# A change to a kernel

A Trainium2 kernel in raw Bass. Each change is traced through the code before it is run; then its result is given, and at the end why.

## The inputs

From the reference program:

~~~python
D_MODEL = 1024
BATCH = 1
SEQ = 256
DEPTH = 2
DEC_BATCH = 8
DEC_SEQ = 16
PAST_LEN = 512
CHUNK = 64
QBLK = 128
N_MIXERS = 2
N_MLA = (DEPTH + 1) // 2
N_RET = DEPTH // 2
MLA_HEADS = D_MODEL // 128
QK_NOPE = 128
QK_ROPE = 64
V_HEAD = 128
Q_LORA = 3 * D_MODEL // 8
KV_LORA = D_MODEL // 4
MLA_SCALE = (QK_NOPE + QK_ROPE) ** -0.5
RET_HEADS = 4
RET_DK = D_MODEL // RET_HEADS
RET_DV = 2 * D_MODEL // RET_HEADS
FFN_DIM = 256 * ((8 * D_MODEL // 3 + 255) // 256)
EPS = 1e-6
ROPE_THETA = 10000.0
kernel_name = 'mla_retention_macaron_stream_step'
_drawn_inputs = setup_inputs
def setup_inputs(seed: int = 0) -> dict:
    key = jax.random.key(seed)
    ks = iter(jax.random.split(key, 40))
    D, F = D_MODEL, FFN_DIM
    def nrm(shape, scale=1.0):
        return jax.random.normal(next(ks), shape, jnp.float32) * scale
    def gain(shape):
        return 1.0 + 0.01 * jax.random.normal(next(ks), shape, jnp.float32)
    return {
        'x_prompt': nrm((BATCH, SEQ, D)),
        'x_sample': nrm((DEC_BATCH, DEC_SEQ, D)),
        'cache_ckv': nrm((N_MLA, DEC_BATCH, PAST_LEN, KV_LORA)),
        'cache_kpe': nrm((N_MLA, DEC_BATCH, PAST_LEN, QK_ROPE)),
        'state_ret': nrm((N_RET, DEC_BATCH, RET_HEADS, RET_DK, RET_DV)),
        'norm_ffn1': gain((DEPTH, D)),
        'w_ffn1_gate': nrm((DEPTH, D, F), D ** -0.5),
        'w_ffn1_up': nrm((DEPTH, D, F), D ** -0.5),
        'w_ffn1_down': nrm((DEPTH, F, D), F ** -0.5),
        'norm_mix': gain((DEPTH, D)),
        'w_dq': nrm((N_MLA, D, Q_LORA), D ** -0.5),
        'q_norm': gain((N_MLA, Q_LORA)),
        'w_uq': nrm((N_MLA, Q_LORA, MLA_HEADS * (QK_NOPE + QK_ROPE)), Q_LORA ** -0.5),
        'w_dkv': nrm((N_MLA, D, KV_LORA + QK_ROPE), D ** -0.5),
        'kv_norm': gain((N_MLA, KV_LORA)),
        'w_uk': nrm((N_MLA, KV_LORA, MLA_HEADS, QK_NOPE), KV_LORA ** -0.5),
        'w_uv': nrm((N_MLA, KV_LORA, MLA_HEADS, V_HEAD), KV_LORA ** -0.5),
        'w_o_mla': nrm((N_MLA, MLA_HEADS * V_HEAD, D), (MLA_HEADS * V_HEAD) ** -0.5),
        'w_ret_in': nrm((N_RET, D, 2 * RET_HEADS * RET_DK + 2 * RET_HEADS * RET_DV), D ** -0.5),
        'ret_gn': gain((N_RET, RET_HEADS * RET_DV)),
        'w_ret_out': nrm((N_RET, RET_HEADS * RET_DV, D), (RET_HEADS * RET_DV) ** -0.5),
        'norm_ffn2': gain((DEPTH, D)),
        'w_ffn2_gate': nrm((DEPTH, D, F), D ** -0.5),
        'w_ffn2_up': nrm((DEPTH, D, F), D ** -0.5),
        'w_ffn2_down': nrm((DEPTH, F, D), F ** -0.5),
        'norm_final': gain((D,)),
    }
def setup_inputs(seed=0):
    import zlib
    import numpy as np
    out = dict(_drawn_inputs(seed))
    spreads = {}
    factors = {'norm_ffn1': 6.905,
     'norm_mix': 3.635,
     'q_norm': 8.0,
     'kv_norm': 5.83,
     'ret_gn': 64.0,
     'norm_ffn2': 21.911,
     'norm_final': 31.365}
    for name, (base, spread) in spreads.items():
        noise = np.random.default_rng([zlib.crc32(name.encode()), seed]).standard_normal(out[name].shape)
        drawn = base * np.exp(spread * noise) if base else spread * noise
        out[name] = jnp.asarray(drawn.astype(out[name].dtype))
    for name, factor in factors.items():
        out[name] = (out[name] * factor).astype(out[name].dtype)
    return out
~~~

## The kernel

This version passes the check below. Parts that the changes do not touch are left out, as marked.

~~~python
from contextlib import ExitStack
import concourse.bass as bass
import numpy as np
from concourse import mybir
from concourse.alu_op_type import AluOpType as ALU
F32 = mybir.dt.float32
F32R = mybir.dt.float32r
ACT = mybir.ActivationFunctionType
AX = mybir.AxisListType
P = 128
D_MODEL, SEQ, DEPTH, DEC_BATCH, DEC_SEQ, PAST_LEN = 1024, 256, 2, 8, 16, 512
CHUNK, QBLK = 64, 128
MLA_HEADS, NOPE, ROPE, Q_LORA, KV_LORA = D_MODEL // 128, 128, 64, 3 * D_MODEL // 8, D_MODEL // 4
MLA_SCALE = (NOPE + ROPE) ** -0.5
RET_HEADS = 4
RET_DK, RET_DV = D_MODEL // RET_HEADS, 2 * D_MODEL // RET_HEADS
FFN_DIM = 256 * ((8 * D_MODEL // 3 + 255) // 256)
EPS = 1e-6
ROPE_THETA = 10000.0
T = SEQ + DEC_BATCH * DEC_SEQ
TT = T // P
KD = D_MODEL // P
KF = FFN_DIM // P
KQ = Q_LORA // P
KV = KV_LORA // P
SLOT = 2 * KD * P
UQ = 2 * (NOPE + ROPE)
HALF = KF // 2
GAINS = [("norm_ffn1", 0), ("norm_mix", 0), ("norm_ffn2", 0), ("norm_ffn1", 1), ("norm_mix", 1), ("norm_ffn2", 1),
         ("norm_final", None), ("q_norm", 0), ("kv_norm", 0), ("ret_gn", 0)]
FINAL_GAIN = 3 * DEPTH * KD
Q_GAIN = FINAL_GAIN + KD
KV_GAIN = Q_GAIN + KQ
# ... lines 34 to 40 stand in the diff
        def sb(name, shape, dt=F32, where=ctx):
            return where.enter_context(nc.sbuf_tensor(name, shape, dt))
        def tile(t, i, n=T):
            flat = t[:, :, :].rearrange("p k n -> p (k n)")
            return flat[:, i * n:(i + 1) * n] if isinstance(i, int) else flat[:, bass.ds(i * n, n)]
        def gain(i):
            return gains[:, i:i + 1] if isinstance(i, int) else gains[:, bass.ds(i, 1)]
        sems = {}
        def sem(name):
            if name not in sems:
                sems[name] = ctx.enter_context(nc.semaphore(name))
            return sems[name]
        X = sb("X", [P, KD, T])
        XH = sb("XH", [P, KD, T], F32R)
        XL = sb("XL", [P, KD, T], F32R)
        RAW = sb("RAW", [P, 2, SLOT])
        WH = sb("WH", [P, 2, SLOT], F32R)
        WL = sb("WL", [P, 2, SLOT], F32R)
        gains = sb("gains", [P, NG])
        ident = sb("ident", [P, P])
        ones = sb("ones", [P, P])
        rsb = sb("rsb", [P, T + TT])
        var = sb("var", [P, T + TT])
        sq = sb("sq", [P, 2, T])
        acc = sb("acc", [P, T])
        bank = [ctx.enter_context(nc.psum_tensor(f"bank{i}", [P, 512], F32)) for i in range(8)]
        gate_ps, up_ps, down_ps, norm_ps, misc_ps = bank[0:2], bank[2:4], bank[4:6], bank[6], bank[7]
        with ExitStack() as r:
            AH = sb("AH", [P, KF, T], F32R, r)
            AL = sb("AL", [P, KF, T], F32R, r)
# ... lines 71 to 83 stand in the diff
            if not (isinstance(c, int) and c < 2):
                sp.wait_ge(lo_done, c - 1)
            for (lo, hi), src in pieces:
                dst = RAW[:, s, lo:hi].rearrange("p (k n) -> p k n", n=src.shape[2])
                sp.dma_start(dst, src).then_inc(raw_in[s], 16)
        def cuts(s, width):
            if width != KQ * UQ:
# ... lines 91 to 95 left out
        def split_hi(act, c, s, turn, width):
            act.wait_ge(raw_in[s], 32 * turn + 32)
            if not (isinstance(c, int) and c < 2):
                act.wait_ge(multiplied, c - 1)
            for dst, src in cuts(s, width):
                ins = act.activation(dst(WH), src, ACT.Copy)
            ins.then_inc(hi_done, 1)
        def split_lo(dve, c, s, width):
            dve.wait_ge(hi_done, c + 1)
            for dst, src in cuts(s, width):
                ins = dve.tensor_tensor(dst(WL), src, dst(WH).bitcast(F32), ALU.subtract)
            ins.then_inc(lo_done, 1)
        def product(pe, ps, w, k, xh, xl, first, last):
            wh, wl = w(WH, k), w(WL, k)
            pe.matmul(ps, wh, xh, start=first, stop=False)
            pe.matmul(ps, wh, xl, start=False, stop=False)
            return pe.matmul(ps, wl, xh, start=False, stop=last)
        def norm_tile_act(act, s, m, g, base=0, xh=XH):
            act.wait_ge(sem(f"x_ready{s}"), m + (base + 1))
            act.activation(tile(xh, m), tile(X, m), ACT.Copy, scale=g).then_inc(sem("xh"), 1)
        def norm_tile_dve(dve, s, m, g, xh=XH, xl=XL):
# ... lines 117 to 126 stand in the diff
                pool.wait_ge(sem("sq"), m + (KD - 1) * s)
                pool.tensor_tensor(acc[:, :], acc[:, :], sq[:, 0, :], ALU.add).then_inc(sem("acc"), 1)
        def square_act(act, s, m):
            if m >= 3:
                act.wait_ge(sem("acc"), KD * s + m - 1)
            act.activation(sq[:, m % 2, :] if m else acc[:, :], X[:, m, :], ACT.Square).then_inc(sem("sq" if m else "acc"), 1)
        def norm_adds_pool(pool, s):
            for m in range(1, KD):
                pool.wait_ge(sem("sq"), (KD - 1) * s + m)
                pool.wait_ge(sem("acc"), KD * s + m)
                pool.tensor_tensor(acc[:, :], acc[:, :], sq[:, m % 2, :], ALU.add).then_inc(sem("acc"), 1)
        def norm_sum_pe(pe, s, columns=slice(0, T + TT)):
            pe.wait_ge(sem("acc"), KD * (s + 1))
            for t in range(TT):
                mm = pe.matmul(norm_ps[:, T + t:T + t + 1], acc[:, t * P:(t + 1) * P], ones[:, 0:1], start=True, stop=True)
            if columns.start < T:
                mm = pe.matmul(norm_ps[:, 0:T], ones[:, :], acc[:, :], start=True, stop=True)
            mm.then_inc(sem("sum_done"), 1)
        def norm_root_dve(dve, s, columns=slice(0, T + TT)):
            dve.wait_ge(sem("sum_done"), s + 1)
            dve.tensor_scalar(var[:, columns], norm_ps[:, columns], 1.0 / D_MODEL, EPS, ALU.mult, ALU.add)\
               .then_inc(sem("var_done"), 1)
            dve.wait_ge(sem("var_done"), 2 * s + 1)
            dve.reciprocal(var[:, columns], var[:, columns]).then_inc(sem("var_done"), 1)
# ... lines 151 to 227 stand in the diff
                self.next_widths = next_widths
                self.n0 = f * KF
                self.gate_done, self.scaled = sem("gate_done"), sem("gate_scaled")
                self.silu_done, self.act_done = sem("silu_done"), sem("act_done")
                self.ah_done, self.al_done, self.silu_scaled = sem("ah_done"), sem("al_done"), sem("silu_scaled")
                self.x_ready = sem(f"x_ready{s + 1}")
            def slot(self, c):
                return c % 2
            def load_gate(self, sp, i, j):
                cols = bass.ds((2 * i + j) * P, P)
# ... lines 238 to 244 stand in the diff
                with sp.Fori(0, KD) as m:
                    for j in (0, 1):
                        c = self.c1 + j + 2 * m
                        k0, k1 = j * HALF, j * HALF + HALF // 2
                        cols = bass.ds(m * P, P)
# ... lines 250 to 262 stand in the diff
                                return W[:, s, at:at + P]
                            if first and j == 0 and part == 0:
                                for k in range(KD):
                                    pe.wait_ge(sem("xh"), KD * self.s + k + 1)
                                    pe.matmul(ps[:, 0:T], w(WH, k), self.xh[:, k, :], start=(k == 0), stop=False)
                                for k in range(KD):
                                    pe.matmul(ps[:, 0:T], w(WL, k), self.xh[:, k, :], start=False, stop=False)
                                for k in range(KD):
                                    pe.wait_ge(sem("xl"), KD * self.s + k + 1)
# ... lines 272 to 285 stand in the diff
                        for j in (0, 1):
                            s = (self.c1 + j) % 2
                            pe.wait_ge(lo_done, self.c1 + j + 2 * mm_ + 4 * i + 1)
                            if j == 0 and not first:
                                pe.wait_ge(self.x_ready, 2 * i + (mm_ - 1))
                            def w(W, k):
                                return W[:, s, k * P:(k + 1) * P]
                            for k in range(HALF):
                                kk = j * HALF + k
                                if first and mm_ == 0:
                                    pe.wait_ge(self.al_done, self.n0 + kk + 1)
# ... lines 297 to 304 stand in the diff
            def act(self, act):
                def gate_pair(i, widths):
                    for j in (0, 1):
                        n = 2 * i + j
                        act.wait_ge(self.scaled, n + (self.n0 + 1))
                        act.activation(si[:, j, :], gs[:, j, :], ACT.Silu).then_inc(self.silu_done, 1)
# ... lines 311 to 317 stand in the diff
                    if width:
                        split_hi(act, self.c1 + 2 + j + 2 * m, (self.c1 + j) % 2, (self.c1 + j) // 2 + 1 + m, width)
# ... lines 320 to 332 stand in the diff
                    split(m, 1, HALF * P)
                    normalise(m)
                split(KD - 1, 0, self.next_widths[0])
                normalise(KD - 1)
                split(KD - 1, 1, self.next_widths[1])
                norm_root_act(act, self.s + 1)
            def dve(self, dve):
                def gate_pair(i, widths):
                    for j in (0, 1):
                        n, c = 2 * i + j, self.c0 + j + 2 * i
                        dve.wait_ge(self.gate_done, n + (self.n0 + 1))
                        if isinstance(i, int) and i == 0 and j == 0:
                            dve.wait_ge(sem("rs"), self.s + 1)
                        dve.tensor_tensor(gs[:, j, :], gate_ps[j][:, 0:T], rsb[:, 0:T], ALU.mult).then_inc(self.scaled, 1)
                        dve.wait_ge(self.silu_scaled, n + (self.n0 + 1))
                        dve.wait_ge(multiplied, c + 1)
                        dve.tensor_tensor(au[:, j, :], up_ps[j][:, 0:T], si[:, j, :], ALU.mult).then_inc(self.act_done, 1)
                        split_lo(dve, c + 2, (self.c0 + j) % 2, widths[j])
# ... lines 351 to 357 stand in the diff
                    c = self.c1 + 2 * m
                    if widths[0]:
                        split_lo(dve, c + 2, self.c1 % 2, widths[0])
                    dve.wait_ge(multiplied, c + 2)
                    return c
                def down_pair(i, widths):
                    for q in (0, 1):
                        m = 2 * i + q
                        c = down(m, widths[q])
                        dve.scalar_tensor_tensor(tile(X, m), down_ps[q][:, 0:T], 0.5, tile(X, m), ALU.mult, ALU.add)\
                           .then_inc(self.x_ready, 1)
                        last = isinstance(m, int) and m == KD - 1
# ... lines 370 to 377 left out
                    down_pair(i, (w, w))
                down_pair(KD // 2 - 1, (w, self.next_widths))
                if not self.last:
                    norm_root_dve(dve, self.s + 1)
            def pool(self, pool):
                pool.wait_ge(sem("rs"), self.s + 1)
                with pool.Fori(0, KF // 2) as i:
# ... lines 385 to 426 stand in the diff
        HQ = MLA_HEADS * DEC_SEQ
        PAST, NEW = slice(0, PAST_LEN), slice(PAST_LEN, PAST_LEN + P)
        LR = KV_LORA + ROPE
        HP = PAST_LEN // 2
        KW = HP + DEC_SEQ
        CACHE_ORDER = tuple(range(0, NC, 2)) + tuple(range(1, NC, 2))
        MASK_ROW = (ROPE, ROPE + 32)
# ... lines 434 to 475 left out
        class Mla:
# ... lines 477 to 487 left out
            def sp(self, sp):
# ... lines 489 to 492 left out
                first, second = (0, KD * P), (KD * P, 2 * KD * P)
# ... lines 494 to 502 left out
                sp.dma_start(wuk[:, :, :], a["w_uk"][0].rearrange("(k p) h n -> p k (h n)", p=P)).then_inc(sem("wuk_in"), 16)
                sp.dma_start(wuv[:, :, :], a["w_uv"][0].rearrange("(k p) h n -> p k (h n)", p=P)).then_inc(sem("wuv_in"), 16)
# ... lines 505 to 508 left out
            def sp_attention(self, sp):
                sp.wait_ge(multiplied, self.c0 + 7)
                sp.wait_ge(sem("m_rope"), 3 + 3 * 4)
                for b in range(DEC_BATCH):
                    if b == NCB:
                        for t in range(TT):
                            sp.wait_ge(sem("m_tok"), t + 1)
                            for o, n, lo, hi in (("ckv", KV_LORA, 0, KV_LORA), ("kpe", ROPE, KV_LORA, LR)):
                                if t < SEQ // P:
                                    dst = out[f"new_{o}_prompt"][0, 0, t * P:(t + 1) * P, :]
                                else:
                                    dst = out[f"new_{o}_sample"][0].rearrange("b s d -> (b s) d")
                                sp.dma_start(dst, tok[:, t, lo:hi]).then_inc(sem("stored"), 16)
# ... lines 522 to 524 left out
                                 a["cache_ckv"][0, b].rearrange("(p k) d -> p k d", k=NC)).then_inc(sem(f"cc_in{b % NCB}"), 16)
                    sp.dma_start(cp[:, b % NCB, :, :],
                                 a["cache_kpe"][0, b].rearrange("(p k) d -> p k d", k=NC)).then_inc(sem(f"cc_in{b % NCB}"), 16)
            def pe(self, pe):
                c0 = self.c0
                def projection(q, k_tiles, xh, xl, at, ready, before_last=None):
                    s = (c0 + q) % 2
                    pe.wait_ge(lo_done, c0 + q + 1)
                    banks = (gate_ps[q % 2], up_ps[q % 2])
                    for part, ps in enumerate(banks):
# ... lines 535 to 540 left out
                                pe.wait_ge(sem("xl"), KD * self.s + k + 1)
                            mm = product(pe, ps[:, 0:T], w, k, xh[:, k, :], xl[:, k, :], k == 0, k == k_tiles - 1)
                        mm.then_inc(multiplied if part else sem("m_part0"), 1)
# ... lines 544 to 547 left out
                def q_sum():
                    pe.wait_ge(sem("m_acc_q"), KQ)
                    pe.matmul(norm_ps[:, 0:T], ones[:, :], acc_q[:, :], start=True, stop=True).then_inc(sem("m_ssq"), 1)
                pe.wait_ge(sem("m_proj"), 2)
                projection(2, KD, XH, XL, two, False, q_sum)
                for g in range(4):
                    q, s = 3 + g, (c0 + 3 + g) % 2
                    pe.wait_ge(lo_done, c0 + q + 1)
                    for part in range(3):
# ... lines 557 to 561 left out
                        if part == 1 and g == 0:
                            pe.wait_ge(sem("m_acc_kv"), KV)
                            pe.wait_ge(sem("m_var_q"), 1)
                            pe.matmul(norm_ps[:, 0:T], ones[:, :], acc_kv[:, :], start=True, stop=True).then_inc(sem("m_sskv"), 1)
# ... lines 566 to 569 left out
                        mm.then_inc(multiplied if part == 2 else sem("m_part0"), 1)
                self.pe_prompt(pe)
                self.pe_sample(pe)
                for g in range(KD // 2):
                    q = 7 + g
                    pe.wait_ge(lo_done, c0 + q + 1)
                    s = (c0 + q) % 2
                    if g >= 2:
                        pe.wait_ge(sem(f"x_ready{self.s + 1}"), 2 * g - 2)
                    for part, ps in enumerate((gate_ps[g % 2], up_ps[g % 2])):
                        def w(W, k):
                            return two(W[:, s, :], part, k)
                        for k in range(KD):
                            if g == 0 and part == 0:
                                pe.wait_ge(sem("m_ol"), MLA_HEADS + k // 4 + 1)
                            mm = product(pe, ps[:, 0:T], w, k, XH[:, k, :], XL[:, k, :], k == 0, k == KD - 1)
                        mm.then_inc(multiplied if part else sem("m_o_part0"), 1)
            def proj_before(self, g, part):
                if g == 0:
                    return (3, 4, 1)[part]
                if g == 1:
# ... lines 591 to 596 stand in the diff
                    pe.wait_ge(sem("m_proj"), taken)
                    for e in range(2):
                        for t in range(KV):
                            h = 2 * i + e
                            mm = pe.transpose(ps[:, (e * KV + t) * P:(e * KV + t + 1) * P],
                                              wuk[:, t, h * P:(h + 1) * P], ident[:, :])
                    mm.then_inc(sem("m_wukT"), 1)
# ... lines 604 to 606 left out
                for i, ps in enumerate((down_ps[0], down_ps[1], norm_ps, misc_ps)):
                    kt_, half = i // 2, i % 2
# ... lines 609 to 612 left out
                for t in range(TT):
# ... lines 614 to 621 left out
                    pe.transpose(ps[:, KV_LORA:KV_LORA + P], kpT[:, t * P:(t + 1) * P], ident[:, :]).then_inc(sem("m_tok_turned"), 1)
# ... lines 623 to 631 left out
                def scores(h):
# ... lines 633 to 638 left out
                    at = 0
# ... lines 640 to 654 left out
                def mix(h):
# ... lines 656 to 661 left out
                    at = 0
# ... lines 663 to 776 left out
            def act(self, act):
# ... lines 778 to 824 left out
                for i in range(MLA_HEADS + 3):
# ... lines 826 to 847 left out
                    if 0 <= h < MLA_HEADS:
# ... lines 849 to 851 left out
                        at = 0
                        for blk in range(NP):
                            n = (blk + 1) * QBLK
                            act.activation(pr[:, h % 2, at:at + n], up_ps[h % 2][:, at:at + n], ACT.Exp,
                                           bias=stat[:, h % 2, 2 + blk:3 + blk], scale=MLA_SCALE,
# ... lines 857 to 884 left out
                act.wait_ge(sem("stored"), 16 * 2 * TT)
# ... lines 886 to 896 left out
            def dve(self, dve):
                c0 = self.c0
                dve.wait_ge(sem("rs"), self.s + 1)
# ... lines 900 to 927 left out
                for g in range(4):
                    q = 3 + g
                    for part in range(3):
# ... lines 931 to 934 left out
                        dst = qn[:, 2 * g + part, :] if part < 2 else pe_raw[:, :]
# ... lines 936 to 958 left out
                for i in range(MLA_HEADS + 3):
# ... lines 960 to 967 left out
                    if 0 <= h < MLA_HEADS:
                        dve.wait_ge(sem("m_scores"), h + 1)
                        at = 0
# ... lines 971 to 981 left out
                        at = 0
# ... lines 983 to 1021 left out
                            dve.wait_ge(sem("stored"), 16 * 2 * TT)
# ... lines 1023 to 1028 left out
            def pool(self, pool):
                pool.wait_ge(multiplied, self.c0)
                pool.wait_ge(sem("acc"), KD * (self.s + 1))
                pool.memset(qp[ROPE:P, :, :], 0.0).then_inc(sem("m_mask"), 1)
                pool.memset(kpT[ROPE:P, :], 0.0).then_inc(sem("m_mask"), 1)
                for blk in range(NP):
                    row, q0 = MASK_ROW[blk], blk * QBLK
# ... lines 1036 to 1084 left out
        HV, E, D = RET_DV, RET_DV // P, RET_DK // P
# ... lines 1086 to 1114 left out
        class Retention:
# ... lines 1116 to 1215 left out
                            pe.wait_ge(sem("xl"), KD * self.s + k + 1)
# ... lines 1217 to 1219 left out
            def pe_head(self, pe, h):
                c = self.c0 + self.PER * h
                def slot(q):
                    return (self.c0 + q) % 2
                def values(j):
                    q, rows = 2 + j, KD // 2
                    pe.wait_ge(lo_done, c + (q + 1))
                    for t, ps in enumerate(self.V_BANKS):
                        for k in range(rows):
                            wh, wl = WH[:, slot(q), k * HV:(k + 1) * HV], WL[:, slot(q), k * HV:(k + 1) * HV]
                            xh, xl = (W[:, rows * j + k, t * P:(t + 1) * P] for W in (XH, XL))
# ... lines 1231 to 1242 left out
                for t, ps in enumerate(self.TURNED_K):
                    for d in range(D):
                        at = (t % 2 * D + d) * P
# ... lines 1246 to 1402 left out
                dve.wait_ge(sem("rs"), self.s + 1)
# ... lines 1404 to 1530 left out
        whole, half = (SLOT, SLOT), (0, 0)
# ... lines 1532 to 1536 left out
        def _(sp):
# ... lines 1538 to 1544 left out
            sp.wait_ge(sem("stored"), 16 * STORES)
        @block.gpsimd
        def _(pool):
# ... lines 1548 to 1551 left out
        def _(act):
# ... lines 1553 to 1557 left out
        def _(dve):
# ... lines 1559 to 1563 left out
        def _(pe):
# ... lines 1565 to 1568 left out
def constants():
# ... lines 1570 to 1578 left out
    scale = RET_DK ** -0.5
# ... lines 1580 to 1582 left out
    for g in lg:
        prompt = np.where(i >= p, np.exp(g * np.maximum(i - p, 0)), 0.0) * scale
        mine = (p // DEC_SEQ == j // DEC_SEQ) & (j % DEC_SEQ >= s)
        sample = np.where(mine, np.exp(g * np.maximum(j % DEC_SEQ - s, 0)), 0.0) * scale
        xi = np.broadcast_to(np.exp(g * (j % DEC_SEQ + 1)), (P, P))
        z = np.exp(g * (DEC_SEQ - 1 - s)) * scale
        even = p // DEC_SEQ % 2 == 0
        zeta = [np.exp(g * (SEQ - 1 - p)) * scale, np.exp(g * (SEQ - 1 - P - p)) * scale, z * even, z * ~even,
                np.full((P, 1), np.exp(g * DEC_SEQ)), np.zeros((P, 3))]
# ... lines 1592 to 1614 stand in the diff
~~~

## The check

Each version is built for the chip and then run in the instruction-level simulator with its race detector on. The run must end, and the outputs must be finite and agree with the reference within bounds. A version can fail by a data race, a semaphore race, a deadlock, NaN or inf, wrong values, a read of memory that it has not written, or a refusal by the build. The simulator fills memory that was never written with NaN and refuses most reads of bytes that still belong to an earlier tile.

## Change 1, to the kernel above

~~~diff
--- before.py
+++ after.py
@@ -34,7 +34,7 @@
 RET_GAIN = KV_GAIN + KV
 NG = RET_GAIN + RET_HEADS * RET_DV // P
 N_NORMS = 3 * DEPTH + 1
-STORES = 3 * TT
+STORES = 2 * TT + KD
 def stream_kernel(nc, a, out):
     ctx = ExitStack()
     with ctx:
@@ -71,13 +71,11 @@
             gs = sb("gs", [P, 2, T], F32, r)
             si = sb("si", [P, 2, T], F32, r)
             au = sb("au", [P, 2, T], F32, r)
-            ytok = sb("ytok", [P, TT, D_MODEL], F32, r)
+            Y = sb("Y", [P, KD, T], F32, r)
+            root_y = sb("root_y", [P, 4], F32, r)
+            spread = sb("spread", [P, TT, P], F32, r)
             X2H = sb("X2H", [P, KD, T], F32R, r)
             X2L = sb("X2L", [P, KD, T], F32R, r)
-        with ExitStack() as r:
-            xtok = sb("xtok", [P, TT, D_MODEL], F32, r)
-            grow0 = sb("grow0", [KD, P], F32, r)
-            grow = sb("grow", [NG - KD, P], F32, r)
         raw_in = [sem("raw_in0"), sem("raw_in1")]
         hi_done, lo_done, multiplied = sem("hi_done"), sem("lo_done"), sem("multiplied")
         def load(sp, c, s, pieces):
@@ -117,10 +115,10 @@
             dve.wait_ge(sem("xh"), m + (KD * s + 1))
             dve.scalar_tensor_tensor(tile(xl, m), tile(X, m), g, tile(xh, m).bitcast(F32),
                                      ALU.mult, ALU.subtract).then_inc(sem("xl"), 1)
-        def norm_sums_pool(pool, s, base=0):
+        def norm_sums_pool(pool, s, base=0, tiles=KD):
             pool.wait_ge(sem(f"x_ready{s}"), base + 1)
             pool.tensor_tensor(acc[:, :], X[:, 0, :], X[:, 0, :], ALU.mult).then_inc(sem("acc"), 1)
-            with pool.Fori(1, KD) as m:
+            with pool.Fori(1, tiles) as m:
                 pool.wait_ge(sem(f"x_ready{s}"), m + (base + 1))
                 pool.wait_ge(sem("acc"), m + KD * s)
                 pool.tensor_tensor(sq[:, 0, :], tile(X, m), tile(X, m), ALU.mult).then_inc(sem("sq"), 1)
@@ -151,77 +149,77 @@
         def norm_root_act(act, s, columns=slice(0, T + TT)):
             act.wait_ge(sem("var_done"), 2 * s + 2)
             act.activation(rsb[:, columns], var[:, columns], ACT.Sqrt).then_inc(sem("rs"), 1)
-        X_HALF = KD // 2
-        def gain_rows(name, li):
-            src = a[name][li] if li is not None else a[name]
-            return src.rearrange("(k p) -> k p", p=P)
+        PAIRS_X = KD // 2
+        def wide(W, s, p):
+            return W[:, s, :].rearrange("p (w k n) -> p w k n", w=2, k=PAIRS_X)[:, :, p, :]
         def start_sp(sp, ffn):
-            ffn.load_gate(sp, 0, 0)
+            for c in (0, 1):
+                cols = slice(c * P, (c + 1) * P)
+                for p in range(PAIRS_X):
+                    if c == 0:
+                        sp.dma_start(X[:, 2 * p:2 * p + 2, :], a["x"][:, 2 * p:2 * p + 2, :]).then_inc(sem(f"x_in{p}"), 16)
+                    for part, w in enumerate((ffn.wg, ffn.wu)):
+                        at = (part * KD + 2 * p) * P
+                        dst = RAW[:, c, at:at + 2 * P].rearrange("p (k n) -> p k n", k=2)
+                        landed = raw_in[c] if p == PAIRS_X - 1 else sem(f"piece_in{c}{p}")
+                        sp.dma_start(dst, w[:, 2 * p:2 * p + 2, cols]).then_inc(landed, 16)
             sp.dma_start(ident[:, :], a["c_ident"]).then_inc(sem("ident_in"), 16)
-            sp.dma_start(grow0[:, :], gain_rows(*GAINS[0])).then_inc(sem("gain0_in"), 16)
-            x_tiles = [a["x_prompt"][0, t * P:(t + 1) * P, :] for t in range(SEQ // P)] + [a["x_sample"].rearrange("b s d -> (b s) d")]
-            for half in range(2):
-                cols = slice(half * D_MODEL // 2, (half + 1) * D_MODEL // 2)
-                for t, src in enumerate(x_tiles):
-                    sp.dma_start(xtok[:, t, cols], src[:, cols]).then_inc(sem(f"xtok_in{half}"), 16)
-            ffn.load_gate(sp, 0, 1)
-            row = 0
-            for name, li in GAINS[1:]:
-                src = gain_rows(name, li)
-                sp.dma_start(grow[row:row + src.shape[0], :], src).then_inc(sem("gain_in"), 16)
-                row += src.shape[0]
         def start_pe(pe):
-            pe.wait_ge(sem("ident_in"), 16)
-            pe.wait_ge(sem("gain0_in"), 16)
-            pe.transpose(misc_ps[:, 0:KD], grow0[:, :], ident[0:KD, 0:KD]).then_inc(sem("gain_turned"), 1)
+            pe.wait_ge(sem("ones_set"), 1)
+            for _ in range(12):
+                pe.matmul(misc_ps[:, 0:P], ones[:, :], ones[:, :], start=True, stop=True)
+        def piece_hi(act, c, p):
+            act.wait_ge(raw_in[c] if p == PAIRS_X - 1 else sem(f"piece_in{c}{p}"), 32)
+            act.activation(wide(WH, c, p), wide(RAW, c, p), ACT.Copy)\
+                .then_inc(hi_done if p == PAIRS_X - 1 else sem("piece_hi"), 1)
+        def piece_lo(dve, c, p):
+            if p == PAIRS_X - 1:
+                dve.wait_ge(hi_done, c + 1)
+            else:
+                dve.wait_ge(sem("piece_hi"), (PAIRS_X - 1) * c + p + 1)
+            dve.tensor_tensor(wide(WL, c, p), wide(RAW, c, p), wide(WH, c, p).bitcast(F32), ALU.subtract)\
+               .then_inc(lo_done if p == PAIRS_X - 1 else sem("piece_lo"), 1)
+        def start_act(act):
+            act.dma_start(gains[:, :], a["gains"]).then_inc(sem("gains_in"), 16)
+            for p in range(PAIRS_X):
+                piece_hi(act, 0, p)
+                if p == 0:
+                    act.wait_ge(sem("gains_in"), 16)
+                act.wait_ge(sem(f"x_in{p}"), 16)
+                for k in (2 * p, 2 * p + 1):
+                    act.activation(XH[:, k, :], X[:, k, :], ACT.Copy, scale=gain(k)).then_inc(sem("xh"), 1)
+            for p in range(PAIRS_X):
+                piece_hi(act, 1, p)
             for k in range(KD):
-                if k % X_HALF == 0:
-                    pe.wait_ge(sem(f"xtok_in{k // X_HALF}"), 16 * TT)
-                if k >= 2:
-                    pe.wait_ge(sem("x_ready0"), k - 1)
-                for t in range(TT):
-                    mm = pe.transpose(down_ps[k % 2][:, t * P:(t + 1) * P], xtok[:, t, k * P:(k + 1) * P],
-                                      ident[:, :])
-                mm.then_inc(sem("x_turned"), 1)
-            pe.wait_ge(sem("gain_in"), 16 * len(GAINS[1:]))
-            pe.wait_ge(sem("gains_set"), 1)
-            pe.transpose(misc_ps[:, 0:NG - KD], grow[:, :], ident[0:NG - KD, 0:NG - KD]).then_inc(sem("gain_turned"), 1)
-        def start_act(act):
-            split_hi(act, 0, 0, 0, SLOT)
-            act.wait_ge(sem("gains_set"), 1)
-            for k in range(KD):
-                norm_tile_act(act, 0, k, gain(k))
-                if k >= 3:
-                    act.wait_ge(sem("acc"), k - 1)
-                act.activation(sq[:, k % 2, :] if k else acc[:, :], X[:, k, :], ACT.Square)\
-                    .then_inc(sem("sq" if k else "acc"), 1)
-            split_hi(act, 1, 1, 0, SLOT)
+                if k == KD // 2:
+                    split_hi(act, 2, 0, 1, SLOT)
+                act.activation(Y[:, k, :] if k else acc[:, :], X[:, k, :], ACT.Square).then_inc(sem("sq" if k else "acc"), 1)
+            split_hi(act, 3, 1, 1, SLOT)
             norm_root_act(act, 0)
         def start_pool(pool):
             pool.memset(ones[:, :], 1.0).then_inc(sem("ones_set"), 1)
+            pool.memset(root_y[:, 3:4], EPS).then_inc(sem("eps_set"), 1)
+        def start_dve(dve):
+            for p in range(PAIRS_X):
+                piece_lo(dve, 0, p)
+                for k in (2 * p, 2 * p + 1):
+                    norm_tile_dve(dve, 0, k, gain(k))
+            for p in range(PAIRS_X):
+                piece_lo(dve, 1, p)
             for k in range(1, KD):
-                pool.wait_ge(sem("sq"), k)
-                pool.wait_ge(sem("acc"), k)
-                pool.tensor_tensor(acc[:, :], acc[:, :], sq[:, k % 2, :], ALU.add).then_inc(sem("acc"), 1)
-        def start_dve(dve):
-            split_lo(dve, 0, 0, SLOT)
-            dve.wait_ge(sem("gain_turned"), 1)
-            dve.tensor_copy(gains[:, 0:KD], misc_ps[:, 0:KD]).then_inc(sem("gains_set"), 1)
-            for k in range(KD + 1):
-                if k < KD:
-                    dve.wait_ge(sem("x_turned"), k + 1)
-                    dve.tensor_copy(X[:, k, :], down_ps[k % 2][:, 0:T]).then_inc(sem("x_ready0"), 1)
-                if k >= 1:
-                    norm_tile_dve(dve, 0, k - 1, gain(k - 1))
-            split_lo(dve, 1, 1, SLOT)
-            dve.wait_ge(sem("gain_turned"), 2)
-            dve.tensor_copy(gains[:, KD:NG], misc_ps[:, 0:NG - KD]).then_inc(sem("gains_set"), 1)
+                if k == KD // 2:
+                    split_lo(dve, 2, 0, SLOT)
+                dve.wait_ge(sem("sq"), k)
+                dve.wait_ge(sem("acc"), k)
+                dve.tensor_tensor(acc[:, :], acc[:, :], Y[:, k, :], ALU.add).then_inc(sem("acc"), 1)
             norm_root_dve(dve, 0)
+            split_lo(dve, 3, 1, SLOT)
         class Ffn:
             def __init__(self, f, li, which, s, c0, next_widths, xh=XH, xl=XL, banks_free=0):
                 self.xh, self.xl, self.banks_free = xh, xl, banks_free
                 self.f, self.s, self.c0, self.c1 = f, s, c0, c0 + KF
-                self.last = s + 1 == N_NORMS - 1
+                self.first, self.last = c0 == 0, s + 1 == N_NORMS - 1
+                self.first_banks = ((down_ps[0], down_ps[1]), (gate_ps[1], up_ps[1])) if self.first else tuple(zip(gate_ps, up_ps))
                 self.wg = a[f"w_ffn{which}_gate"][li].rearrange("(k p) n -> p k n", p=P)
                 self.wu = a[f"w_ffn{which}_up"][li].rearrange("(k p) n -> p k n", p=P)
                 self.wd = a[f"w_ffn{which}_down"][li].rearrange("(k p) n -> p k n", p=P)
@@ -238,7 +236,7 @@
                 load(sp, self.c0 + j + 2 * i, (self.c0 + j) % 2, [((0, KD * P), self.wg[:, :, cols]),
                                                                   ((KD * P, 2 * KD * P), self.wu[:, :, cols])])
             def sp(self, sp):
-                first = 1 if self.c0 == 0 or self.last else 0
+                first = 1 if self.first or self.last else 0
                 with sp.Fori(first, KF // 2) as i:
                     self.load_gate(sp, i, 0)
                     self.load_gate(sp, i, 1)
@@ -250,13 +248,30 @@
                         load(sp, c, (self.c1 + j) % 2,
                              [((0, HALF // 2 * P), self.wd[:, k0:k1, cols]),
                               ((HALF // 2 * P, HALF * P), self.wd[:, k1:k0 + HALF, cols])])
+            def pe_start(self, pe):
+                for j, banks in enumerate(self.first_banks):
+                    for k in range(KD):
+                        if k == KD - 2:
+                            pe.wait_ge(lo_done, j + 1)
+                        elif k % 2 == 0:
+                            pe.wait_ge(sem("piece_lo"), (PAIRS_X - 1) * j + k // 2 + 1)
+                        at = [(part * KD + k) * P for part in (0, 1)]
+                        for n, (W, x, made) in enumerate(((WH, XH, "xh"), (WL, XH, "xh"), (WH, XL, "xl"))):
+                            if j == 0 and n != 1:
+                                pe.wait_ge(sem(made), k + 1)
+                            for part, ps in enumerate(banks):
+                                mm = pe.matmul(ps[:, 0:T], W[:, j, at[part]:at[part] + P], x[:, k, :],
+                                               start=(k == 0 and n == 0), stop=(k == KD - 1 and n == 2))
+                                if k == KD - 1 and n == 2:
+                                    mm.then_inc(multiplied if part else self.gate_done, 1)
             def pe(self, pe):
                 def gate_pair(i, first):
+                    unused = self.first and isinstance(i, int)
                     for j in (0, 1):
                         s = (self.c0 + j) % 2
                         pe.wait_ge(lo_done, self.c0 + j + 2 * i + 1)
                         for part, ps in ((0, gate_ps[j]), (1, up_ps[j])):
-                            if not first:
+                            if not first and not (unused and j == 0):
                                 pe.wait_ge(self.act_done if part else self.scaled, 2 * i + (self.n0 + j - 1))
                             def w(W, k):
                                 at = (part * KD + k) * P
@@ -272,14 +287,20 @@
                                     mm = pe.matmul(ps[:, 0:T], w(WH, k), self.xl[:, k, :], start=False, stop=(k == KD - 1))
                             else:
                                 for k in range(KD):
+                                    if unused and j == 0 and part == 0 and k == 2:
+                                        norm_sum_pe(pe, self.s)
                                     mm = product(pe, ps[:, 0:T], w, k, self.xh[:, k, :], self.xl[:, k, :], k == 0, k == KD - 1)
                             mm.then_inc(multiplied if part else self.gate_done, 1)
                             if first and j == 0 and part == 0:
                                 norm_sum_pe(pe, self.s)
                 if self.banks_free:
                     pe.wait_ge(sem(f"x_ready{self.s}"), self.banks_free)
-                gate_pair(0, True)
-                with pe.Fori(1, KF // 2) as i:
+                if self.first:
+                    self.pe_start(pe)
+                    gate_pair(1, False)
+                else:
+                    gate_pair(0, True)
+                with pe.Fori(2 if self.first else 1, KF // 2) as i:
                     gate_pair(i, False)
                 def down_pair(i, first):
                     for mm_ in (0, 1):
@@ -297,8 +318,6 @@
                                 mm = product(pe, down_ps[mm_][:, 0:T], w, k, AH[:, kk, :], AL[:, kk, :],
                                              kk == 0, kk == KF - 1)
                             mm.then_inc(multiplied, 1)
-                        if self.last and not (first and mm_ == 0):
-                            turn_y(pe, 2 * i + mm_ - 1, 1 - mm_)
                 down_pair(0, True)
                 with pe.Fori(1, KD // 2) as i:
                     down_pair(i, False)
@@ -311,7 +330,14 @@
                         split_hi(act, self.c0 + 2 + j + 2 * i, (self.c0 + j) % 2, (self.c0 + j) // 2 + 1 + i, widths[j])
                         act.wait_ge(self.act_done, n + (self.n0 + 1))
                         act.activation(tile(AH, n), au[:, j, :], ACT.Copy).then_inc(self.ah_done, 1)
-                with act.Fori(0, KF // 2 - 1) as i:
+                if self.first:
+                    for j in (0, 1):
+                        act.wait_ge(self.scaled, j + 1)
+                        act.activation(si[:, j, :], gs[:, j, :], ACT.Silu).then_inc(self.silu_done, 1)
+                    for j in (0, 1):
+                        act.wait_ge(self.act_done, j + 1)
+                        act.activation(AH[:, j, :], au[:, j, :], ACT.Copy).then_inc(self.ah_done, 1)
+                with act.Fori(1 if self.first else 0, KF // 2 - 1) as i:
                     gate_pair(i, (SLOT, SLOT))
                 gate_pair(KF // 2 - 1, (HALF * P, HALF * P))
                 def split(m, j, width):
@@ -320,13 +346,11 @@
                 def normalise(m):
                     norm_tile_act(act, self.s + 1, m, gain(m + KD * (self.s + 1)))
                 if self.last:
-                    for m in range(KD):
-                        if m < KD - 1:
-                            split(m, 0, HALF * P)
-                            split(m, 1, HALF * P)
-                        gain_y(act, m)
-                        if m >= 1:
-                            take_y(act, m - 1)
+                    act.wait_ge(sem("eps_set"), 1)
+                    act.activation(root_y[:, 0:1], root_y[:, 3:4], ACT.Sqrt).then_inc(sem("y_rooted"), 1)
+                    with act.Fori(0, KD - 1) as m:
+                        split(m, 0, HALF * P)
+                        split(m, 1, HALF * P)
                     return
                 with act.Fori(0, KD - 1) as m:
                     split(m, 0, HALF * P)
@@ -351,7 +375,17 @@
                         dve.wait_ge(self.ah_done, n + (self.n0 + 1))
                         dve.tensor_tensor(tile(AL, n), au[:, j, :], tile(AH, n).bitcast(F32), ALU.subtract).then_inc(self.al_done, 1)
                 dve.wait_ge(sem("rs"), self.s + 1)
-                with dve.Fori(0, KF // 2 - 1) as i:
+                if self.first:
+                    for j in (0, 1):
+                        dve.wait_ge(self.gate_done, j + 1)
+                        dve.tensor_tensor(gs[:, j, :], self.first_banks[j][0][:, 0:T], rsb[:, 0:T], ALU.mult).then_inc(self.scaled, 1)
+                    for j in (0, 1):
+                        dve.wait_ge(self.silu_scaled, j + 1)
+                        dve.wait_ge(multiplied, j + 1)
+                        dve.tensor_tensor(au[:, j, :], self.first_banks[j][1][:, 0:T], si[:, j, :], ALU.mult).then_inc(self.act_done, 1)
+                        dve.wait_ge(self.ah_done, j + 1)
+                        dve.tensor_tensor(AL[:, j, :], au[:, j, :], AH[:, j, :].bitcast(F32), ALU.subtract).then_inc(self.al_done, 1)
+                with dve.Fori(1 if self.first else 0, KF // 2 - 1) as i:
                     gate_pair(i, (SLOT, SLOT))
                 gate_pair(KF // 2 - 1, (HALF * P, HALF * P))
                 def down(m, widths):
@@ -385,42 +419,41 @@
                     for j in (0, 1):
                         pool.wait_ge(self.silu_done, 2 * i + (self.n0 + j + 1))
                         pool.tensor_tensor(si[:, j, :], si[:, j, :], rsb[:, 0:T], ALU.mult).then_inc(self.silu_scaled, 1)
-                norm_sums_pool(pool, self.s + 1)
-        TOKEN_COLUMNS = slice(T, T + TT)
-        def gain_y(act, m):
-            act.wait_ge(sem(f"x_ready{N_NORMS - 1}"), m + 1)
-            act.activation(gs[:, m % 2, :], X[:, m, :], ACT.Copy, scale=gain(FINAL_GAIN + m)).then_inc(sem("y_gained"), 1)
-        def turn_y(pe, m, slot):
-            pe.wait_ge(sem("y_gained"), m + 1)
-            if not isinstance(m, int) or m >= 2:
-                pe.wait_ge(sem("y_taken"), m - 1)
+                norm_sums_pool(pool, self.s + 1, tiles=KD - 1 if self.last else KD)
+        def end_pe(pe):
+            sums = norm_ps[:, T:T + TT]
+            pe.wait_ge(sem("acc"), KD * N_NORMS - 1)
             for t in range(TT):
-                mm = pe.transpose(gate_ps[slot][:, t * P:(t + 1) * P], gs[:, slot, t * P:(t + 1) * P], ident[:, :])
-            mm.then_inc(sem("y_turned"), 1)
-        def take_y(act, m):
-            act.wait_ge(sem("y_turned"), m + 1)
-            act.activation(ytok[:, :, m * P:(m + 1) * P],
-                           gate_ps[m % 2][:, 0:T].rearrange("p (t n) -> p t n", n=P), ACT.Copy).then_inc(sem("y_taken"), 1)
-        def end_pe(pe):
-            turn_y(pe, KD - 1, (KD - 1) % 2)
-            norm_sum_pe(pe, N_NORMS - 1, TOKEN_COLUMNS)
+                pe.matmul(sums[:, t:t + 1], acc[:, t * P:(t + 1) * P], ones[:, 0:1], start=True, stop=False)
+            pe.wait_ge(sem("sq_last"), 1)
+            for t in range(TT):
+                mm = pe.matmul(sums[:, t:t + 1], sq[:, 1, t * P:(t + 1) * P], ones[:, 0:1], start=False, stop=True)
+            mm.then_inc(sem("sum_done"), 1)
+            for t in range(TT):
+                pe.wait_ge(sem("y_spread"), t + 1)
+                mm = pe.matmul(misc_ps[:, t * P:(t + 1) * P], ones[:, :], spread[:, t, :], start=True, stop=True)
+            mm.then_inc(sem("y_root_in"), 1)
         def end_act(act):
-            take_y(act, KD - 1)
-            norm_root_act(act, N_NORMS - 1, TOKEN_COLUMNS)
-            act.wait_ge(sem("rs"), N_NORMS)
-            act.activation(ytok[:, 1, :], ytok[:, 1, :], ACT.Copy, scale=rsb[:, T + 1:T + 2]).then_inc(sem("y_done1"), 1)
+            act.wait_ge(sem(f"x_ready{N_NORMS - 1}"), KD)
+            act.activation(sq[:, 1, :], X[:, KD - 1, :], ACT.Square).then_inc(sem("sq_last"), 1)
+            act.wait_ge(sem("sum_done"), N_NORMS)
+            act.wait_ge(sem("y_rooted"), 1)
+            act.activation(root_y[:, 0:TT], norm_ps[:, T:T + TT], ACT.Sqrt, bias=root_y[:, 3:4], scale=1.0 / D_MODEL)\
+               .then_inc(sem("y_rooted"), 1)
         def end_dve(dve):
-            norm_root_dve(dve, N_NORMS - 1, TOKEN_COLUMNS)
-            dve.wait_ge(sem("y_taken"), KD)
-            dve.wait_ge(sem("rs"), N_NORMS)
-            for t in (0, 2):
-                dve.tensor_scalar(ytok[:, t, :], ytok[:, t, :], rsb[:, T + t:T + t + 1], None, ALU.mult).then_inc(sem("y_done0"), 1)
+            dve.wait_ge(sem("y_rooted"), 2)
+            dve.reciprocal(root_y[:, 0:TT], root_y[:, 0:TT]).then_inc(sem("y_inverse"), 1)
+            dve.wait_ge(sem("y_inverse"), 1)
+            for t in range(TT):
+                dve.tensor_scalar(spread[:, t, :], ident[:, :], root_y[:, t:t + 1], None, ALU.mult).then_inc(sem("y_spread"), 1)
+            dve.wait_ge(sem("y_root_in"), 1)
+            for m in range(KD):
+                dve.scalar_tensor_tensor(Y[:, m, :], X[:, m, :], gain(FINAL_GAIN + m), misc_ps[:, 0:T],
+                                         ALU.mult, ALU.mult).then_inc(sem("y_done"), 1)
         def end_sp(sp):
-            for t in range(TT):
-                sp.wait_ge(sem(f"y_done{t % 2}"), t // 2 + 1)
-                dst = out["y_prompt"][0, t * P:(t + 1) * P, :] if t < SEQ // P else \
-                    out["y_sample"].rearrange("b s d -> (b s) d")
-                sp.dma_start(dst, ytok[:, t, :]).then_inc(sem("stored"), 16)
+            for m in range(KD):
+                sp.wait_ge(sem("y_done"), m + 1)
+                sp.dma_start(out["y"][:, m, :], Y[:, m, :]).then_inc(sem("stored"), 16)
         NP = SEQ // QBLK
         SC = NP * (NP + 1) // 2 * QBLK
         NC = PAST_LEN // P
@@ -591,6 +624,7 @@
                     return (5, 6, 1)[part]
                 return 6 + 3 * (g - 2) + part + 1
             def pe_prompt(self, pe):
+                pe.wait_ge(sem("ident_in"), 16)
                 pe.wait_ge(sem("wuk_in"), 16)
                 pe.wait_ge(sem("wuv_in"), 16)
                 for i, (ps, taken) in enumerate(((gate_ps[1], 15), (up_ps[1], 15), (gate_ps[0], 16), (up_ps[0], 17))):
@@ -1592,23 +1626,32 @@
         heads.append(np.concatenate([prompt, prompt[:, 0:P], sample, xi] + zeta, axis=1))
     return {"c_ident": np.eye(P, dtype=f), "c_mla": mla, "c_rtab": np.concatenate(angles(RET_DK), axis=1),
             "c_ret": np.concatenate(heads, axis=1).astype(f)}
-INPUTS = ["x_prompt", "x_sample", "cache_ckv", "cache_kpe", "state_ret", "norm_ffn1", "w_ffn1_gate", "w_ffn1_up",
-          "w_ffn1_down", "norm_mix", "w_dq", "q_norm", "w_uq", "w_dkv", "kv_norm", "w_uk", "w_uv", "w_o_mla",
-          "w_ret_in", "ret_gn", "w_ret_out", "norm_ffn2", "w_ffn2_gate", "w_ffn2_up", "w_ffn2_down", "norm_final"]
-OUTPUTS = [("y_prompt", (1, SEQ, D_MODEL)), ("y_sample", (DEC_BATCH, DEC_SEQ, D_MODEL)),
+INPUTS = ["cache_ckv", "cache_kpe", "state_ret", "w_ffn1_gate", "w_ffn1_up", "w_ffn1_down", "w_dq", "w_uq", "w_dkv",
+          "w_uk", "w_uv", "w_o_mla", "w_ret_in", "w_ret_out", "w_ffn2_gate", "w_ffn2_up", "w_ffn2_down"]
+OUTPUTS = [("y", (P, KD, T)),
            ("new_ckv_prompt", (1, 1, SEQ, KV_LORA)), ("new_kpe_prompt", (1, 1, SEQ, ROPE)),
            ("new_state_prompt", (1, 1, RET_HEADS, RET_DK, RET_DV)),
            ("new_ckv_sample", (1, DEC_BATCH, DEC_SEQ, KV_LORA)), ("new_kpe_sample", (1, DEC_BATCH, DEC_SEQ, ROPE)),
            ("new_state_sample", (1, DEC_BATCH, RET_HEADS, RET_DK, RET_DV))]
+def rows_on_partitions(x):
+    return x.reshape(-1, P).T
+def tiles_first(x):
+    return x.T.reshape(x.shape[1] // P, P, x.shape[0]).transpose(1, 0, 2)
 def kernel(**inputs):
     import concourse.bacc as bacc
     from concourse.bass_utils import run_bass_kernel_spmd
     nc = bacc.Bacc("TRN2", target_bir_lowering=False, num_devices=1)
     arrays = {f"{n}_dram": np.ascontiguousarray(inputs[n]) for n in INPUTS}
+    frames = np.concatenate([np.asarray(inputs["x_prompt"])[0], np.asarray(inputs["x_sample"]).reshape(-1, D_MODEL)])
+    arrays["x_dram"] = np.ascontiguousarray(tiles_first(frames))
+    arrays["gains_dram"] = np.ascontiguousarray(np.concatenate(
+        [rows_on_partitions(np.asarray(inputs[n])[li] if li is not None else np.asarray(inputs[n])) for n, li in GAINS], axis=1))
     arrays.update({f"{n}_dram": x for n, x in constants().items()})
     a = {n[:-5]: nc.dram_tensor(n, x.shape, mybir.dt.from_np(x.dtype), kind="ExternalInput").ap()
          for n, x in arrays.items()}
     out = {n: nc.dram_tensor(f"{n}_dram", shape, F32, kind="ExternalOutput").ap() for n, shape in OUTPUTS}
     stream_kernel(nc, a, out)
     r = run_bass_kernel_spmd(nc, [arrays], core_ids=[0]).results[0]
-    return tuple(r[f"{n}_dram"] for n, _ in OUTPUTS)
+    y = r["y_dram"].transpose(2, 1, 0).reshape(T, D_MODEL)
+    rest = tuple(r[f"{n}_dram"] for n, _ in OUTPUTS[1:])
+    return (y[:SEQ].reshape(1, SEQ, D_MODEL), y[SEQ:].reshape(DEC_BATCH, DEC_SEQ, D_MODEL)) + rest
~~~

### Trace

1. Hunks in order.
- STORES becomes 2*TT+KD = 14.
- `ytok`, `xtok`, `grow0` and `grow` go; `Y`, `root_y` and `spread` arrive in the Ffn region.
- `norm_sums_pool` takes `tiles`.
- The start is rewritten: x and weights arrive in pair pieces, gains by one DMA, squares go to `Y`, and DVE adds. New semaphores: `x_in*`, `piece_in*`, `piece_hi`, `piece_lo`, `gains_in`, `eps_set`.
- The first Ffn gets `pe_start`, `first_banks`, and its own ACT and DVE blocks for n = 0, 1.
- The last Ffn drops `gain_y`/`turn_y`/`take_y`. The end uses `sq_last`, `y_rooted`, `y_inverse`, `y_spread`, `y_root_in`, `y_done`, and banks `norm_ps` and `misc_ps`.
- `pe_prompt` waits for `ident_in`; the host lays out x, gains and y.

2. Space, in bytes per partition. X, XH, XL: 36864. RAW, WH, WL: 49152. gains 308, ident and ones 1024, rsb and var 3096, sq 3072, acc 1536. That gives 95052. AH and AL (KF = 22) 67584, gs/si/au 9216, Y 12288, root_y 16, spread 1536, X2H/X2L 24576. The total is 210268, against about 208 KiB. Rounding small tensors up adds under 100 bytes, so it fits.

3. Start loads: do pieces match their views? For p=1, part=1 the DMA writes at (8+2)*128 = 1280. `wide` splits 2048 into w=2, k=4, n=256, so w=1, p=1 starts at 1024+256 = 1280. Each piece has two DMAs, hence 32 on its own semaphore. `raw_in[c]` gets 32 from p=3, and `split_hi(act, 2, 0, 1, SLOT)` then waits for 64. Chunk 2's load waits `lo_done` ≥ 1, which follows ACT's wait for 32, so the increments cannot be confused.

4. Piece counts. ACT raises `piece_hi` three times for c=0 and three for c=1; `piece_lo` waits for 3c+p+1. PE waits for `piece_lo` 1, 2, 3 and then `lo_done` 1 at k=6; for j=1 it waits for 4, 5, 6 and `lo_done` 2. XH and XL are guarded by `xh` and `xl` ≥ k+1. Who orders gains for DVE? `norm_tile_dve` waits on `xh`, which ACT raises only after `gains_in`.

5. Start norm: can it deadlock? ACT performs squares 0..3, then `split_hi` of chunk 2, which needs `multiplied` ≥ 1 from `pe_start` j=0. That needs only pieces and XL that are already queued ahead. DVE adds k=1..3, does `split_lo` 2, adds up to `acc` = 8, then waits for `sum_done`. PE passes `lo_done` ≥ 3, and at k=2 of gate_pair(1) runs `norm_sum_pe`, raising `sum_done`. DVE continues to `split_lo` 3, giving `lo_done` 4 for j=1. The chain moves forward throughout.

6. First Ffn banks. j=0 uses down_ps[0] and down_ps[1]; j=1 uses gate_ps[1] and up_ps[1]. gate_pair(1), j=0 writes gate_ps[0] and up_ps[0], unused until then, so its skipped wait is harmless. j=1 waits `scaled` ≥ 2 and `act_done` ≥ 2, exactly the readers of the reused banks. Down products first wait `al_done` ≥ 1, after DVE's j=0 reads of both down banks. ACT produces both silus before waiting `act_done`; DVE scales both before waiting `silu_scaled`; Pool starts at i=0. ACT and DVE then resume at i=1 with chunk 4 and turn 2. These counts agree.

7. Removed producer: `x_ready0` is no longer incremented. Its printed users would be norm s=0 helpers, now replaced by `x_in*`, and `banks_free`. The first Ffn's construction is left out; `banks_free` defaults to 0.

8. Identity and EPS. `pe.wait_ge(sem("ident_in"), 16)` precedes the prompt transposes. DVE's later read of ident follows many PE-to-DVE waits. `root_y[:, 3:4]` is set at the start and read at the very end, while it lies in the Ffn region that mixers may overlay. It sits 89088 bytes into that region. Mixer allocations are left out, so an overwrite cannot be decided here.

9. End counts. s = 6: `acc` starts at 48. `norm_sums_pool` with tiles=7 raises it once, then for m=1..6, reaching 55. PE waits `KD * N_NORMS - 1` = 55, which matches. ACT squares X tile 7 into sq[:,1,:] after `x_ready6` ≥ 8; Pool uses only sq[:,0,:]. `sum_done` goes from 6 to 7, the value ACT awaits. The Sqrt reads PSUM on ACT with scale 1/1024 and a bias column, legal operands.

10. End sums in PSUM: do the three columns accumulate? The first loop is `pe.matmul(sums[:, t:t + 1], acc[...], ones[:, 0:1], start=True, stop=False)` for t = 0, 1, 2. The second is `start=False, stop=True` with sq tile 7. Each output is 128 partitions of one column, at 384, 385 and 386 of `norm_ps`. All lie in one 2 KiB bank and the same four quadrants. The Trainium skill's PSUM page states that a `first_mm` matmul clears the written bits of the whole bank on the quadrants it writes, leaving data intact, and that a later matmul without it overwrites where the bit is clear.

11. By hand:
- t=0, start: bit 384 set, value = sum of squares over tiles 0..6.
- t=1, start: all bits cleared, then 385 set. Bit 384 is now clear.
- t=2, start: all cleared, then 386 set. Bits 384 and 385 are clear.
- Second loop t=0: bit 384 clear, so the tile-7 sum overwrites the seven-tile sum.
- t=1: bit 385 clear, overwritten likewise.
- t=2: bit 386 set, so it adds correctly.

Does anything re-set the bits between the loops? Only `pe.wait_ge(sem("sq_last"), 1)` stands there, and PE writes land in issue order. The loss occurs on every schedule. The older `norm_sum_pe` uses complete one-matmul groups per column, where nothing is added after another start.

12. Consequence. Prompt tokens 0..255 get a mean square from 128 features instead of 1024, about one eighth. The inverse root is then about 2.8 times too large. `spread` places it on the diagonal, `ones` broadcasts it, and `Y` takes it with no later correction. Sample tokens (t=2) escape this. Values stay finite, since squares are non-negative and EPS is added if intact.

13. Remaining end. `y_spread` 1..3 gates each PE broadcast; `y_root_in` follows the last; misc_ps columns 0..383 fit one bank. These are single-matmul groups, so clearing bits there costs nothing. `y_done` 1..8 gates eight stores, and 6+8 = 14 matches STORES. Host gains have 48+8+3+2+16 = 77 columns, and y returns through transpose(2,1,0) in token order.

14. Weighing. The overlay of EPS is only possible on the printed lines; the lost partial sums in step 11 are certain on every order. No earlier race or deadlock was found. The forecast is that the run ends with finite but wrong prompt outputs.

Verdict before the run: it gives wrong values (chance of passing: 6 in 100).

### Result

The version read memory that it had not written, or went out of bounds.

~~~text
RuntimeError: Attempt to read data for sbuf tensor root_y (id: 25) accessed memory that's potentially conflicting with
  - nsp (line 42, 
~~~

## Trying a fix

The message, cut after "line 42,", reports a read of `root_y` whose bytes now belong to `nsp`, likely a mixer's tensor. Step 8 left that overlay open. `start_pool` sets `root_y[:, 3:4]` once, in the Ffn region; mixers reuse the region, and the last Ffn's ACT block reads the column as its Sqrt input without a new write. The line `root_y = sb("root_y", [P, 4], F32, r)` set it off. EPS and the roots need bytes that no mixer owns. `var` is always allocated, and its last reader ends at `rs` = 6, for which the last Ffn's Pool already waits; a wider permanent area could overfill a mixer. Steps 10 and 11 hold too: each column's two matmuls must run before the next column's start.

~~~diff
--- before.py
+++ after.py
@@ -73,5 +73,4 @@
             au = sb("au", [P, 2, T], F32, r)
             Y = sb("Y", [P, KD, T], F32, r)
-            root_y = sb("root_y", [P, 4], F32, r)
             spread = sb("spread", [P, TT, P], F32, r)
             X2H = sb("X2H", [P, KD, T], F32R, r)
@@ -199,5 +198,4 @@
         def start_pool(pool):
             pool.memset(ones[:, :], 1.0).then_inc(sem("ones_set"), 1)
-            pool.memset(root_y[:, 3:4], EPS).then_inc(sem("eps_set"), 1)
         def start_dve(dve):
             for p in range(PAIRS_X):
@@ -348,5 +346,5 @@
                 if self.last:
                     act.wait_ge(sem("eps_set"), 1)
-                    act.activation(root_y[:, 0:1], root_y[:, 3:4], ACT.Sqrt).then_inc(sem("y_rooted"), 1)
+                    act.activation(var[:, T:T + 1], var[:, 0:1], ACT.Sqrt).then_inc(sem("y_rooted"), 1)
                     with act.Fori(0, KD - 1) as m:
                         split(m, 0, HALF * P)
@@ -416,4 +414,6 @@
             def pool(self, pool):
                 pool.wait_ge(sem("rs"), self.s + 1)
+                if self.last:
+                    pool.memset(var[:, 0:1], EPS).then_inc(sem("eps_set"), 1)
                 with pool.Fori(0, KF // 2) as i:
                     for j in (0, 1):
@@ -426,6 +426,6 @@
             for t in range(TT):
                 pe.matmul(sums[:, t:t + 1], acc[:, t * P:(t + 1) * P], ones[:, 0:1], start=True, stop=False)
-            pe.wait_ge(sem("sq_last"), 1)
-            for t in range(TT):
+                if t == 0:
+                    pe.wait_ge(sem("sq_last"), 1)
                 mm = pe.matmul(sums[:, t:t + 1], sq[:, 1, t * P:(t + 1) * P], ones[:, 0:1], start=False, stop=True)
             mm.then_inc(sem("sum_done"), 1)
@@ -439,12 +439,12 @@
             act.wait_ge(sem("sum_done"), N_NORMS)
             act.wait_ge(sem("y_rooted"), 1)
-            act.activation(root_y[:, 0:TT], norm_ps[:, T:T + TT], ACT.Sqrt, bias=root_y[:, 3:4], scale=1.0 / D_MODEL)\
+            act.activation(var[:, T:T + TT], norm_ps[:, T:T + TT], ACT.Sqrt, bias=var[:, 0:1], scale=1.0 / D_MODEL)\
                .then_inc(sem("y_rooted"), 1)
         def end_dve(dve):
             dve.wait_ge(sem("y_rooted"), 2)
-            dve.reciprocal(root_y[:, 0:TT], root_y[:, 0:TT]).then_inc(sem("y_inverse"), 1)
+            dve.reciprocal(var[:, T:T + TT], var[:, T:T + TT]).then_inc(sem("y_inverse"), 1)
             dve.wait_ge(sem("y_inverse"), 1)
             for t in range(TT):
-                dve.tensor_scalar(spread[:, t, :], ident[:, :], root_y[:, t:t + 1], None, ALU.mult).then_inc(sem("y_spread"), 1)
+                dve.tensor_scalar(spread[:, t, :], ident[:, :], var[:, T + t:T + t + 1], None, ALU.mult).then_inc(sem("y_spread"), 1)
             dve.wait_ge(sem("y_root_in"), 1)
             for m in range(KD):
~~~

EPS is now written after the mixers into bytes that stay allocated, and ACT still waits for `eps_set`. The roots sit in other columns of `var`, which the last norm no longer uses. Each PSUM column finishes before another start clears the bits, with `sum_done` counted as before. Space shrinks. The remaining risks are a left-out reader of `var` and `spread`, which still shares bytes with mixer tensors but is always written before it is read. Chance of passing: 82 in 100.

The patched version passed the check.

The run confirms that the version with all hunks passes; it was not run on a chip. The patch cures both faults, but no run tested the PSUM hunk alone. It gives up an overlap: the seven-tile sums of columns 385 and 386 now also wait for `sq_last`. Two sentences of the try ask for too much. The roots, like `spread`, are written after the mixers and before they are read, so only EPS had to be written later or kept elsewhere; a late memset into `root_y` would likely have served as well, but was not run. Nor must each column's two matmuls precede the next column's start, if only the first matmul in the bank is given `start=True` and only the last `stop=True`. That `nsp` is a mixer tensor, that no left-out line reads `var` later, and that a wider permanent area could overfill a mixer are guesses at left-out lines.

## Why change 1 failed

The rule comes from the code and the check: a value that must outlive a region cannot be held in it if a later phase that reuses the region writes its bytes before the value is read. `eps_set` orders the memset before the read but does not keep the bytes. Before the change there was no such value: EPS entered as an immediate in `norm_root_dve`, and the roots lay in `var` and `rsb`, which are permanent.

The second fault has its own rule, from the Trainium skill's PSUM page: a start clears the written bits of the whole bank on its quadrants, so a column that still has to add loses its partial sum if another column of that bank and those quadrants starts in between. Before the change each of these columns was one whole matmul, with nothing left to add.

If a mixer tensor writes the bytes of `root_y`, a chip would use its data as EPS and as the Sqrt bias. The printed lines do not show that write, so the harm is likely, not run.

The trace in hindsight. Step 8 had the cause in hand: "it lies in the Ffn region that mixers may overlay". It left it as undecidable, and step 14 ranked it below the PSUM fault. Step 8 also placed the read "at the very end", although the last Ffn's ACT stream reads the column first. Step 14 also ignored order: that first read stands before the last Ffn's down splits, while the sums of steps 10 to 12 come in `end_pe`, later.

Steps 10 to 12 hold by the Trainium skill's PSUM page: columns 384 and 385 lose seven tiles' sums. That is a real second fault, which no run showed by itself. The other counts, 210268 bytes, 55 and 14, recount correctly.

To carry over. When a change holds a value in a scoped region, check whether any read of it comes after other phases that reuse the region, with no new write in between; a semaphore on the write does not preserve the bytes. Of two faults, a refused read stops the run where it happens, and a fault that comes later in the run does not show.
